# A change to a kernel

A Trainium2 kernel in Tile. Each change is traced through the code before it is run; then its result is given, and at the end why.

## The inputs

From the reference program:

~~~python
D_MODEL = 1024
BATCH = 1
SEQ = 256
DEPTH = 2
PL_DIM = 256
EPS = 1e-6
A_WIDTH = 512
A_GROUPS = 8
CONV_W = 3
SB_HEADS = 8
SB_HEAD_DIM = 64
SB_WIDTH = SB_HEADS * SB_HEAD_DIM
Q_BLOCK = 128
IN_EVEN = 3 * A_WIDTH + 3 * SB_WIDTH
MIX_EVEN = A_WIDTH + SB_WIDTH
C_WIDTH = 2048
C_GROUPS = 8
C_GROUP_DIM = C_WIDTH // C_GROUPS
CHUNK = 128
N_GROUPS = 4
EXP_PER_GROUP = 8
N_EXPERTS = N_GROUPS * EXP_PER_GROUP
TOP_K = 2
D_EXPERT = 256
N_EVEN = (DEPTH + 1) // 2
N_ODD = DEPTH // 2
kernel_name = "hybrid_conv_stickbreak_gmlp_hmoe"
_drawn_inputs = setup_inputs
def setup_inputs(seed: int = 0) -> dict:
    key = jax.random.key(seed)
    ks = jax.random.split(key, 24)
    D = D_MODEL
    return {
        "x": _nrm(ks[0], (BATCH, SEQ, D), 1.0),
        "p": _nrm(ks[1], (DEPTH, BATCH, SEQ, PL_DIM), 1.0),
        "norm_mix": _gain(ks[2], (DEPTH, D)),
        "norm_ffn": _gain(ks[3], (DEPTH, D)),
        "norm_pl": _gain(ks[4], (DEPTH, D)),
        "final_norm": _gain(ks[5], (D,)),
        "w_in_even": _nrm(ks[6], (N_EVEN, D, IN_EVEN), D ** -0.5),
        "conv_w_even": _nrm(ks[7], (N_EVEN, CONV_W, A_WIDTH), CONV_W ** -0.5),
        "w_out_even": _nrm(ks[8], (N_EVEN, MIX_EVEN, D), MIX_EVEN ** -0.5),
        "w_in_odd": _nrm(ks[9], (N_ODD, D, 2 * C_WIDTH), D ** -0.5),
        "g_v_odd": _gain(ks[10], (N_ODD, C_WIDTH)),
        "w_s_odd": _nrm(ks[11], (N_ODD, C_GROUPS, CHUNK, CHUNK), CHUNK ** -0.5),
        "b_s_odd": 1.0 + _nrm(ks[12], (N_ODD, C_GROUPS, CHUNK), 0.02),
        "w_out_odd": _nrm(ks[13], (N_ODD, C_WIDTH, D), C_WIDTH ** -0.5),
        "router_c": _nrm(ks[14], (DEPTH, D, N_GROUPS), D ** -0.5),
        "router_c_b": _nrm(ks[15], (DEPTH, N_GROUPS), 0.01),
        "router_f": _nrm(ks[16], (DEPTH, D, N_EXPERTS), D ** -0.5),
        "router_f_b": _nrm(ks[17], (DEPTH, N_EXPERTS), 0.01),
        "moe_w1": _nrm(ks[18], (DEPTH, N_EXPERTS, D, D_EXPERT), D ** -0.5),
        "moe_w3": _nrm(ks[19], (DEPTH, N_EXPERTS, D, D_EXPERT), D ** -0.5),
        "moe_w2": _nrm(ks[20], (DEPTH, N_EXPERTS, D_EXPERT, D), D_EXPERT ** -0.5),
        "w_pe": _nrm(ks[21], (DEPTH, PL_DIM, D), PL_DIM ** -0.5),
        "w_pg": _nrm(ks[22], (DEPTH, D, D), D ** -0.5),
    }
def setup_inputs(seed=0):
    import zlib
    import numpy as np
    out = dict(_drawn_inputs(seed))
    spreads = {}
    factors = {'norm_pl': 34.405,
     'final_norm': 7.271,
     'g_v_odd': 25.588,
     'b_s_odd': 17.959,
     'router_c_b': 24.66,
     'router_f_b': 3.669}
    for name, (base, spread) in spreads.items():
        noise = np.random.default_rng([zlib.crc32(name.encode()), seed]).standard_normal(out[name].shape)
        drawn = base * np.exp(spread * noise) if base else spread * noise
        out[name] = __import__('jax').numpy.asarray(drawn.astype(out[name].dtype))
    for name, factor in factors.items():
        out[name] = (out[name] * factor).astype(out[name].dtype)
    return out
~~~

## The kernel

This version passes the check below. Parts that the changes do not touch are left out, as marked.

~~~python
from contextlib import ExitStack
import concourse.bass as bass
import concourse.tile as tile
from concourse import mybir
from concourse.bass import ds
F32 = mybir.dt.float32
F32R = mybir.dt.float32r
BF16 = mybir.dt.bfloat16
I32 = mybir.dt.int32
AF = mybir.ActivationFunctionType
ALU = mybir.AluOpType
AX = mybir.AxisListType
P = 128
T = 256
D = 1024
KD = 8
EPS = 1e-6
NG = 4
EPG = 8
NQ = 8
CAP = 32
NE = 32
DE = 256
# ... lines 24 to 32 stand in the diff
AHEAD = 2
OVER_AT = 5
REST_AT = 3
WARM = 28
GAP_WARM = 40
PE_AT = 4
ALIGN = 64
FFN_C, PL_C, MIX_C, NCOL = 28, 44, 60, 68
EVEN_ENG = "aadaad"
def body(tc, x, p, norm_mix, norm_ffn, norm_pl, final_norm,
# ... lines 43 to 49 left out
    cp = ctx.enter_context(tc.tile_pool(name="cp", bufs=1))
    rawp = ctx.enter_context(tc.tile_pool(name="rawp", bufs=BUFS))
    ap_ = ctx.enter_context(tc.tile_pool(name="actp", bufs=2))
    sp_ = ctx.enter_context(tc.tile_pool(name="smallp", bufs=2))
    pp = ctx.enter_context(tc.tile_pool(name="pp", bufs=2, space=bass.MemoryType.PSUM))
    def f(a):
        return a.bitcast(F32)
    def psum(name, tag="mm", dt=F32):
        n = 1024 if tag == "y" else 512
        return pp.tile([P, n], dt, name=name, tag=tag)
    def big(name, shape, dt=F32):
        return rawp.tile(shape, dt, name=name, tag="raw")
    act_tag = {"rbc": "ST", "rows": "ST", "grows": "ST", "jp": "S"}
    def carve(name, *widths):
        t, o, views = big(name, [P, 2048]), 0, []
        for w in widths:
            views.append(t[:, o:o + w])
            o += w
        return views
    def act(name, shape, dt=F32):
        return ap_.tile(shape, dt, name=name, tag=act_tag.get(name, name),
                        bufs=1 if name == "junk" else 2)
    pairs = ("gts", "ss", "rstd", "msq")
    def small(name, shape, dt=F32):
        return sp_.tile(shape, dt, name=name, tag=name, bufs=2 if name in pairs else 1)
    loads, units = [], []
    pos = {"load": 0, "split": 0, "take": 0, "hold": HOLD[0]}
    raws = {}
    done = {}
    def add_unit(srcs, eng="a", pieces=None, col=None):
        loads.append(srcs)
        width = sum(src.shape[1] * src.shape[2] for src, _ in srcs)
        units.append((width, eng, pieces or max(MIX_PIECES, len(srcs)), col))
    def emit_loads():
        while (pos["load"] < len(loads)
               and len(raws) + 2 * len(done) + 1 + SPARE + pos["hold"] <= BUFS):
            i = pos["load"]
            raw = rawp.tile([P, 2048], F32, name="raw", tag="raw")
            for src, o in loads[i]:
                a, b = src.shape[1], src.shape[2]
                nc.sync.dma_start(raw[:, o:o + a * b].rearrange("p (a b) -> p a b", b=b), src)
            raws[i] = raw
            pos["load"] += 1
    def split_pieces(i, apart=False):
        width, eng, pieces, col = units[i]
        wh = rawp.tile([P, 2048], F32R, name="wh", tag="raw")
        wl = rawp.tile([P, 2048], F32R, name="wl", tag="raw")
        raw = raws.pop(i)
        done[i] = (wh, wl)
        def hi(j):
            c = slice(j * width // pieces, (j + 1) * width // pieces)
            if col is not None:
                nc.scalar.activation(wh[:, c], raw[:, c], AF.Copy, scale=cols[:, col + j:col + j + 1])
            elif eng == "a":
                nc.scalar.copy(wh[:, c], raw[:, c])
            else:
                nc.vector.tensor_copy(wh[:, c], raw[:, c])
        def lo(j):
            c = slice(j * width // pieces, (j + 1) * width // pieces)
            if col is not None:
                nc.vector.scalar_tensor_tensor(wl[:, c], raw[:, c], cols[:, col + j:col + j + 1],
                                               f(wh[:, c]), op0=ALU.mult, op1=ALU.subtract)
            else:
                nc.vector.tensor_tensor(wl[:, c], raw[:, c], f(wh[:, c]), op=ALU.subtract)
# ... lines 114 to 119 left out
    def ahead(n=None, between=None):
        while pos["split"] < min(pos["take"] + (AHEAD if n is None else n), len(units)):
            if units[pos["split"]][1] is None:
                pos["split"] += 1
                continue
            for i, pc in enumerate(split_pieces(pos["split"])):
# ... lines 126 to 129 left out
            pos["split"] += 1
# ... lines 131 to 133 left out
    def take(b, defer=False, keep=False):
        i = pos["take"]
        ahead(1 if defer else AHEAD + 1)
        pos["take"] += 1
# ... lines 138 to 142 left out
    def take_raw(n, b):
        first = pos["take"]
        pos["take"] += n
        pos["split"] = max(pos["split"], pos["take"])
# ... lines 147 to 153 left out
    def col_chunk(w, c0, parts=1, **kw):
        v = w[:, c0:c0 + 256].rearrange("(k p) n -> p k n", p=P)
        n = KD // parts
# ... lines 157 to 167 left out
    def moe_units(li):
# ... lines 169 to 171 left out
        for q in range(NQ):
            four(moe_w1, q, KD)
# ... lines 174 to 177 left out
            four(moe_w3, q, KD)
# ... lines 179 to 212 left out
    h = cp.tile([P, 2, D], F32, name="h")
    grows = act("grows", [8, P])
    rows = act("rows", [NCOL, P])
    nc.sync.dma_start(h[:, 0], x[0, 0:P, :])
    nc.sync.dma_start(grows, norm_mix[0].rearrange("(j c) -> j c", c=P))
    nc.sync.dma_start(h[:, 1], x[0, P:T, :])
    emit_loads()
    ones_b = cp.tile([P, P], BF16, name="ones_b")
    nc.vector.memset(ones_b, 1.0)
    mhalf = cp.tile([P, 2], F32, name="mhalf")
    nc.vector.memset(mhalf, -0.5)
    pone = small("pone", [P, 1])
    nc.vector.memset(pone, 1.0)
    nc.gpsimd.tensor_tensor(pone, pone, mhalf[:, 0:1], op=ALU.pow)
    jp = act("jp", [P, P])
    nc.gpsimd.iota(jp, pattern=[[1, P]], base=0, channel_multiplier=-1,
                   allow_small_or_imprecise_dtypes=True)
    ident = cp.tile([P, P], F32, name="ident")
    nc.vector.tensor_scalar(ident, jp, 0.0, None, op0=ALU.is_equal)
    ident_b = cp.tile([P, P], BF16, name="ident_b")
    nc.vector.tensor_copy(ident_b, ident)
    negmask = cp.tile([P, P], BF16, name="negmask")
    nc.vector.tensor_scalar(negmask, jp, 0.0, NEG, op0=ALU.is_le, op1=ALU.mult)
    negtri = cp.tile([P, P], F32R, name="negtri")
    nc.vector.tensor_scalar(negtri, jp, 0.0, -1.0, op0=ALU.is_le, op1=ALU.mult)
    negones = cp.tile([P, P], F32R, name="negones")
    nc.vector.tensor_scalar(negones, jp, 0.0, -1.0, op0=ALU.mult, op1=ALU.add)
    upper_b = cp.tile([P, P], BF16, name="upper_b")
    nc.vector.tensor_scalar(upper_b, jp, 0.0, None, op0=ALU.is_gt)
    causal = cp.tile([P, P], F32, name="causal")
    nc.vector.tensor_scalar(causal, jp, 0.0, None, op0=ALU.is_ge)
    slots = cp.tile([P, CAP], F32, name="slots")
    nc.gpsimd.iota(slots, pattern=[[1, CAP]], base=-1000, channel_multiplier=0,
                   allow_small_or_imprecise_dtypes=True)
    own = cp.tile([P, 2, EPG], F32, name="own")
    nc.gpsimd.iota(own, pattern=[[-4 * CAP, 2], [CAP, EPG]], base=0, channel_multiplier=-1,
                   allow_small_or_imprecise_dtypes=True)
    low = small("low", [P, 2, EPG])
    nc.vector.tensor_scalar(low, own, float(-CAP), None, op0=ALU.is_gt)
    nc.vector.scalar_tensor_tensor(own, own, 0.0, low, op0=ALU.is_le, op1=ALU.mult)
    thr = cp.tile([P, 8, 8], F32, name="thr")
    nc.gpsimd.iota(thr, pattern=[[-1, 8], [1, 8]], base=0, channel_multiplier=0,
                   allow_small_or_imprecise_dtypes=True)
    nc.vector.tensor_scalar(thr, thr, 0.0, -1e-37, op0=ALU.is_lt, op1=ALU.mult)
    for c0, g in ((FFN_C, norm_ffn), (PL_C, norm_pl), (MIX_C, norm_mix[1:2, :])):
        n = 8 * g.shape[0]
        nc.gpsimd.dma_start(rows[c0:c0 + n, :], g.rearrange("l (j c) -> (l j) c", c=P))
    gffn = cp.tile([P, 2, KD], F32, name="gffn")
    nc.gpsimd.dma_start(gffn, norm_ffn.rearrange("l (p k) -> p l k", k=KD))
    cp.tile([P, ALIGN // 4], F32, name="pad")
    nc.gpsimd.dma_start(rows[0:12, :], conv_w_even[0].rearrange("i (j c) -> (i j) c", c=P))
    nc.gpsimd.dma_start(rows[12:28, :], g_v_odd[0].rearrange("(j c) -> j c", c=P))
    gcols = cp.tile([P, 8], F32, name="gcols")
    cols = cp.tile([P, NCOL], F32, name="cols")
    conv_c, gv_c = 0, 12
    def make_cols(dst, src, n, warm=0):
        tpc = psum("tpc", "tp")
        for _ in range(warm):
            nc.tensor.matmul(tpc[:, 128:256], ones_b, ones_b, start=True, stop=True)
        nc.tensor.transpose(tpc[:, 0:n], src, ident[0:n, 0:n])
        nc.vector.tensor_copy(dst, tpc[:, 0:n])
    def router_operands(li):
        wr = cp.tile([P, KD, 36], F32, name=f"wr{li}", tag="wr")
        nc.gpsimd.dma_start(wr[:, :, 0:NG], router_c[li].rearrange("(k p) n -> p k n", p=P))
        nc.gpsimd.dma_start(wr[:, :, NG:36], router_f[li].rearrange("(k p) n -> p k n", p=P))
        br = cp.tile([P, 36], F32, name=f"br{li}", tag="br", bufs=2)
# ... lines 279 to 281 left out
    class Norm:
        def __init__(self):
            self.ss = small("ss", [P, 2, 2])
            self.r = None
        def square(self, tt, n):
            c = slice(n * 512, (n + 1) * 512)
            junk = act("junk", [P, 512], BF16)
            nc.scalar.activation(junk, h[:, tt, c], AF.Square, scale=1.0 / 32.0,
                                 accum_out=self.ss[:, tt, n:n + 1])
        def rstd(self, tts=(0, 1)):
            if self.r is None:
                self.r = small("rstd", [P, 2])
            s = slice(tts[0], tts[-1] + 1)
            rstd_of(self.r[:, s], self.ss[:, s, 0], self.ss[:, s, 1])
            return self.r
        def rows(self):
            ps = psum("rb", "tp")
            for tt in range(2):
                nc.tensor.transpose(ps[:, tt * P:(tt + 1) * P],
                                    self.r[:, tt:tt + 1].to_broadcast([P, P]), ident)
            rb = act("rbc", [P, T])
            nc.vector.tensor_copy(rb, ps[:, 0:T])
            return rb
    def rstd_of(r, a, b):
        e = small("msq", [P, 2])[:, 0:a.shape[1]]
        nc.vector.scalar_tensor_tensor(e, a, EPS, b, op0=ALU.add, op1=ALU.add)
        nc.gpsimd.tensor_tensor(r, e, mhalf[:, 0:a.shape[1]], op=ALU.pow)
    def turned(tt, n):
        tp = psum("tp", "tp")
        for j in range(4):
            k = 4 * n + j
            nc.tensor.transpose(tp[:, j * P:(j + 1) * P], h[:, tt, k * P:(k + 1) * P], ident)
        return tp.rearrange("p (k t) -> p k t", t=P)
    def turn(tt, n, hi, lo, col=None):
        tv = turned(tt, n)
        dh = hi[:, 4 * n:4 * n + 4, tt * P:(tt + 1) * P]
        if col is not None:
            xt = big("xt", [P, 4, P])
            g = cols[:, col + 4 * n:col + 4 * n + 4].unsqueeze(2).to_broadcast([P, 4, P])
# ... lines 321 to 327 left out
    def proj_cols(xH, xL, first=False):
# ... lines 329 to 331 left out
        for c in range(2):
            s = slice(c * P, (c + 1) * P)
            o = ps[:, c * T:(c + 1) * T]
            seqs.append([[(o, w[:, k, s], xx[:, k, :]) for k in range(KD)]
                         for w, xx in ((wh, xH), (wh, xL), (wl, xH))])
        if first:
            seq = [m for i in range(3) for k in range(KD) for m in (seqs[0][i][k], seqs[1][i][k])]
        else:
            seq = [m for c in range(2) for i in range(3) for m in seqs[c][i]]
        for i, (o, w, xx) in enumerate(seq):
            st = i == 0 or (not first and i == 3 * KD)
            nc.tensor.matmul(o, w, xx, start=st, stop=True if first else i % (3 * KD) == 3 * KD - 1,
                             skip_group_check=first)
        return ps.rearrange("p (c t) -> p c t", t=T)
    def proj_rows(xH, xL, tag="mm", hook=None, mid=None):
        pss = [psum("pr", tag)[:, 0:512] for _ in range(2)]
# ... lines 348 to 356 left out
    def rows_part(ps, xH, xL, wh, wl, i, tt, c, between=None):
# ... lines 358 to 360 left out
    def out_acc(ps, ys, first, last, after=None, more=0):
        ahead(1 if last else AHEAD + 1 + more)
        wh, wl = take(D, True)
        for n in range(2):
            c = slice(n * 512, (n + 1) * 512)
            for tt in range(2):
                s = slice(tt * P, (tt + 1) * P)
                mm3(ps[tt][:, c], [(yH[:, s], yL[:, s]) for yH, yL in ys],
# ... lines 369 to 371 left out
    def add_h(ps, tt, n):
        c = slice(n * 512, (n + 1) * 512)
        nc.vector.tensor_tensor(h[:, tt, c], h[:, tt, c], ps, op=ALU.add)
# ... lines 375 to 377 left out
    def permuted(xc, tt):
        nc.scalar.copy(xc[:, tt], h[:, tt, :].rearrange("t (p k) -> t k p", k=KD))
    def finish_mixer(li, ops, ys, nxt, wr):
        pos["hold"] = MOE_HOLD[0]
        g = cols[:, FFN_C + 8 * li:FFN_C + 8 * li + 8].unsqueeze(2).to_broadcast([P, KD, 36])
        nc.vector.tensor_tensor(wr, wr, g, op=ALU.mult)
        hT = big("hT", [P, KD, T])
        lps = psum("lps", "mm")
        def logits(tt, n):
            for k in range(4 * n, 4 * n + 4):
                nc.tensor.matmul(lps[:, tt * 64:tt * 64 + 36], hT[:, k, tt * P:(tt + 1) * P],
                                 wr[:, k, :], start=(tt == 0 and k == 0), stop=True,
                                 skip_group_check=True)
        def after(tt, n):
            add_h(ops[tt][:, n * 512:(n + 1) * 512], tt, n)
            if n == 0 or tt == 0:
                nxt.square(tt, n)
            if (tt, n) == (0, 1):
                turn_plain(0, 0, hT)
# ... lines 397 to 402 stand in the diff
        nxt.rstd()
        logits(0, 0)
        turn_plain(1, 1, hT)
        xc = big("xc", [P, 2, KD, P])
        for tt in range(2):
            permuted(xc, tt)
        logits(1, 0)
# ... lines 410 to 412 left out
        for _ in range(GAP_WARM):
            nc.tensor.matmul(wps[:, 0:P], ones_b, ones_b, start=True, stop=True)
        return lps, xc
    def bt(a):
        return a.unsqueeze(1).to_broadcast([P, 2, T])
    def even_mixer(norm, late_loads):
        xH = big("xTH", [P, KD, T], F32R)
        xL = big("xTL", [P, KD, T], F32R)
        nc.scalar.activation(small("warm", [P, 1]), mhalf[:, 0:1], AF.Square)
        make_cols(gcols, grows, 8, WARM)
        xps = [psum("xps", t)[:, 0:512].rearrange("p (k a t) -> p k a t", a=2, t=P)
               for t in ("y", "y", "tp", "tp")]
        for tt in range(2):
            for k in range(KD):
                nc.tensor.transpose(xps[k // 2][:, k % 2, tt, :], h[:, tt, k * P:(k + 1) * P],
                                    ident)
        first = split_pieces(0, apart=True)
        pos["split"] = 1
        def view(a):
            return a.rearrange("p (a t) -> p a t", t=P)
        for n in range(2):
            norm.square(0, n)
        for k in range(KD):
# ... lines 436 to 453 stand in the diff
        make_cols(cols, rows, NCOL)
        rb = norm.rows()
        nc.vector.scalar_tensor_tensor(qk[:, 0, 0:2, :], ps, 0.125, bt(rb), op0=ALU.mult,
                                       op1=ALU.mult)
        ps = proj_cols(xH, xL)
        nc.vector.scalar_tensor_tensor(qk[:, 0, 2:4, :], ps, 0.125, bt(rb), op0=ALU.mult,
                                       op1=ALU.mult)
        rb2 = act("rbc", [P, T])
        nc.vector.tensor_tensor(rb2, rb, rb, op=ALU.mult)
        for i in range(2):
            ps = proj_cols(xH, xL)
# ... lines 465 to 471 stand in the diff
        yL = big("yL", [P, 8, T], F32R)
        zs, sps, xs = {}, {}, {}
        def att_z(hp):
            z = pp.tile([P, 2, 512], F32, name="z", tag="y")
            rows = [slice(i * 64, (i + 1) * 64) for i in range(2)]
            for i, rr in enumerate(rows):
                nc.tensor.matmul(z[:, i, 0:256], qk[rr, 1, hp, 0:P], qk[rr, 0, hp, :], start=True,
                                 stop=True)
            for i, rr in enumerate(rows):
                nc.tensor.matmul(z[:, i, 256:384], qk[rr, 1, hp, P:T], qk[rr, 0, hp, P:T],
                                 start=False, stop=True, skip_group_check=True)
            for i in range(2):
                for c in (0, 256):
                    nc.tensor.matmul(z[:, i, c:c + P], ident_b, negmask, start=False, stop=True,
                                     skip_group_check=True)
            zs[hp] = z
        def att_soft(hps):
            att = big("att", [P, 2, 2, 384])
            for i, hp in enumerate(hps):
                sps[hp] = att[:, i]
                nc.scalar.activation(sps[hp], zs[hp][:, :, 0:384], AF.Abs)
            ahead(3)
            for hp in hps:
                nc.scalar.activation(sps[hp], sps[hp], AF.Exp, scale=-1.0)
            for hp in hps:
                nc.scalar.activation(sps[hp], sps[hp], AF.Ln, bias=1.0)
            for hp in hps:
                nc.vector.scalar_tensor_tensor(sps[hp], zs[hp][:, :, 0:384], 0.0, sps[hp],
                                               op0=ALU.max, op1=ALU.add)
                x = rawp.tile([P, 2048], F32R, name="spx", tag="raw")
                xs[hp] = [x[:, j * 768:j * 768 + 768].rearrange("p (i t) -> p i t", i=2)
                          for j in range(2)]
                nc.scalar.copy(xs[hp][0], sps[hp])
                nc.vector.tensor_tensor(xs[hp][1], sps[hp], f(xs[hp][0]), op=ALU.subtract)
        def att_sum(hp):
            z = zs[hp]
            for i in range(2):
                for x in xs[hp]:
                    nc.tensor.matmul(z[:, i, 0:384], negtri, x[:, i], start=False, stop=True,
                                     skip_group_check=True)
                for x in xs[hp]:
                    nc.tensor.matmul(z[:, i, 128:256], negones, x[:, i, 256:384], start=False,
                                     stop=True, skip_group_check=True)
            nc.scalar.activation(sps[hp], z[:, :, 0:384], AF.Exp)
        def att_av(hp):
            aT = sps[hp]
            yb = psum("yb", "tp")[:, 0:T]
            for tt, c in ((0, slice(0, T)), (1, slice(P, T))):
                for i in range(2):
                    vs = slice(hp * P + i * 64, hp * P + (i + 1) * 64)
                    nc.tensor.matmul(yb[i * 64:(i + 1) * 64, c], v[:, tt, vs],
                                     aT[:, i, c.start + 128 * tt:c.stop + 128 * tt],
# ... lines 524 to 543 stand in the diff
            nc.vector.tensor_tensor(acc, bps, acc, op=ALU.mult)
            nc.scalar.copy(yH[:, 2 * i:2 * i + 2, :], acc)
            nc.vector.tensor_tensor(yL[:, 2 * i:2 * i + 2, :], acc, f(yH[:, 2 * i:2 * i + 2, :]),
                                    op=ALU.subtract)
        for i in range(2):
# ... lines 549 to 562 stand in the diff
            conv_out(bps, acc, i)
        pos["hold"] = HOLD[1]
        ops = [psum("ops", "y") for _ in range(2)]
        nxt = Norm()
        for i, kt in enumerate(EVEN_ORDER):
            ys = [(yH[:, kt + j, :], yL[:, kt + j, :]) for j in range(2)]
            if i < 3:
                out_acc(ops, ys, i == 0, False, more=i == 2)
            if i == 3:
                lps, xc = finish_mixer(0, ops, ys, nxt, late["r"][0])
# ... lines 573 to 578 stand in the diff
            pss = proj_rows(xH, xL, ("mm", "y")[b % 2], hook=hook if b == 0 else None)
            if b == 0:
                r = norm.rstd()
            if b == 1:
                rb = norm.rows()
            if b == 2:
                make_w_sT()
            for tt in range(2):
                nc.scalar.activation(v[tt][:, b, :], pss[tt], AF.Gelu_apprx_tanh,
                                     scale=r[:, tt:tt + 1])
                sq = act("junk", [P, 512], BF16)
# ... lines 590 to 598 stand in the diff
        ss = small("ssv", [P, 2, 2])
        nc.vector.tensor_tensor(ss, ssp[:, :, 0:2], ssp[:, :, 2:4], op=ALU.add)
        rv = small("rv", [P, 2])
        rstd_of(rv, ss[:, :, 0], ss[:, :, 1])
        wms = big("wms", [P, 2, 8, P])
        for c in range(2):
            nc.vector.tensor_scalar(wms[:, c], w_sT, rv[:, c:c + 1], None, op0=ALU.mult)
        def gate(i, u):
            u, gt = u
            gps = psum("gps", "tp").rearrange("p (j t) -> p j t", t=T)
            for j in range(2):
                dt = 2 * i + j
                for c in range(2):
                    vs = slice((dt % 4) * P, (dt % 4) * P + P)
                    nc.tensor.matmul(gps[:, j, c * P:(c + 1) * P], v[c][:, dt // 4, vs],
                                     wms[:, c, i, :], start=True, stop=True)
            for j in range(2):
                dt = 2 * i + j
                bb = b_bc[:, i, :].unsqueeze(1).to_broadcast([P, 2, P])
                nc.vector.scalar_tensor_tensor(
                    gt[:, j, :].rearrange("p (c t) -> p c t", t=P),
# ... lines 620 to 633 stand in the diff
        for i in range(8):
            ys_next = gate(i + 1, u) if i < 7 else None
            if i < 7:
                out_acc(ops, ys, i == 0, False, more=i == 6)
# ... lines 638 to 646 stand in the diff
    def turn_p(ptok):
        pHL = big("pHL", [P, 2, 2, T], F32R)
        pH, pL = pHL[:, 0], pHL[:, 1]
        for tt in range(2):
            tp = psum("tp", "tp")
            for k in range(2):
                nc.tensor.transpose(tp[:, k * P:(k + 1) * P], ptok[:, tt, k::2], ident)
            tv = tp[:, 0:256].rearrange("p (k t) -> p k t", t=P)
# ... lines 655 to 662 left out
        ps = psum("peps", "tp")
        mm3(ps, [(pH[:, j, s], pL[:, j, s]) for j in range(2)],
            [(wh[:, j, n * 512:(n + 1) * 512], wl[:, j, n * 512:(n + 1) * 512])
             for j in range(2)], True, True)
        nc.scalar.copy(pe[:, tt, n * 512:(n + 1) * 512], ps)
    def moe(li, norm, lps, xc, br):
        r = norm.r
        lg = small("lg", [P, 2, 36])
        def bc(a, n):
            return a.unsqueeze(2).to_broadcast([P, 2, n])
        def rank_in(vals, n, tagp):
            d = small(tagp + "d", [P, 2, n, n])
            nc.vector.tensor_tensor(d, vals.unsqueeze(2).to_broadcast([P, 2, n, n]),
                                    vals.unsqueeze(3).to_broadcast([P, 2, n, n]), op=ALU.subtract)
            nc.vector.tensor_tensor(d, d, thr[:, 0:n, 0:n].unsqueeze(1).to_broadcast([P, 2, n, n]),
                                    op=ALU.is_gt)
            rk = small(tagp + "r", [P, 2, n])
            nc.vector.tensor_reduce(rk, d, axis=AX.X, op=ALU.add)
            return rk
        def by_expert(a, b):
            return (a.unsqueeze(2).to_broadcast([P, 2, NG, EPG]),
                    b.unsqueeze(3).to_broadcast([P, 2, NG, EPG]))
        rps = psum("rps", "mm")
        for tt in range(2):
            nc.vector.scalar_tensor_tensor(lg[:, tt], lps[:, tt * 64:tt * 64 + 36], r[:, tt:tt + 1],
                                           br, op0=ALU.mult, op1=ALU.add)
        lc = lg[:, :, 0:NG]
        G = small("G", [P, 2, NG])
        nc.vector.tensor_scalar(G, rank_in(lc, NG, "c"), 0.5, None, op0=ALU.is_lt)
        pr = small("pr", [P, 2, NG, EPG])
        nc.vector.tensor_tensor(pr, lg[:, :, NG:36].rearrange("p a (g e) -> p a g e", e=EPG),
                                G.unsqueeze(3).to_broadcast([P, 2, NG, EPG]), op=ALU.mult)
        lsel = small("lsel", [P, 2, EPG])
        nc.vector.tensor_reduce(lsel, pr.rearrange("p a g e -> p a e g"), axis=AX.X, op=ALU.add)
        rk = rank_in(lsel, EPG, "f")
        Mb = small("Mb", [P, 2, NG, EPG], BF16)
        for tt in range(2):
# ... lines 700 to 703 left out
        for tt in range(2):
            o = rps[:, NE * tt:NE * tt + NE]
            for a in range(tt + 1):
                nc.tensor.matmul(o, ones_b if a < tt else upper_b, Mf[:, a, :],
                                 start=(tt == 0), stop=True, skip_group_check=True)
        for a in range(2):
            nc.tensor.matmul(rps[:, 64:64 + NE], ones_b, Mf[:, a, :], start=False,
                             stop=True, skip_group_check=True)
        rank = rps[:, 0:64].rearrange("p (a e) -> p a e", a=2)
        place = small("place", [P, 2, NE])
        nc.vector.scalar_tensor_tensor(place, Mf, -1000.0, rank, op0=ALU.mult, op1=ALU.add)
        S, xg = {}, {}
        def select(g):
            S[g] = act("S", [P, 2, EPG, CAP])
            for tt in range(2):
                nc.vector.tensor_tensor(
                    S[g][:, tt], place[:, tt, g * EPG:(g + 1) * EPG].unsqueeze(2).to_broadcast(
                        [P, EPG, CAP]),
                    slots.unsqueeze(1).to_broadcast([P, EPG, CAP]), op=ALU.is_equal)
            S[g] = S[g].rearrange("p a e s -> p a (e s)")
        def gather(g, k0, n, tag, c0=0, c1=256):
            if k0 == 0 and c0 == 0:
                xg[g] = big("xg", [P, KD, 256])
            m = c1 - c0
            ps = psum("gat", tag)[:, 0:n * m].rearrange("p (k t) -> p k t", t=m)
            for k in range(n):
                for tt in range(2):
                    nc.tensor.matmul(ps[:, k], xc[:, tt, k0 + k, :], S[g][:, tt, c0:c1],
                                     start=(tt == 0), stop=(tt == 1))
            nc.vector.tensor_tensor(xg[g][:, k0:k0 + n, c0:c1], ps,
                                    gffn[:, li, k0:k0 + n].unsqueeze(2).to_broadcast([P, n, m]),
                                    op=ALU.mult)
        select(0)
        gather(0, 0, 4, "y", 0, P)
        gather(0, 4, 4, "y", 0, P)
        mc, m1 = small("mc", [P, 2]), small("m1", [P, 2])
        nc.vector.tensor_reduce(mc, lc, axis=AX.X, op=ALU.max)
        nc.vector.tensor_reduce(m1, lsel, axis=AX.X, op=ALU.max)
        ec = small("ec", [P, 2, NG])
        nc.vector.tensor_tensor(ec, lc, bc(mc, NG), op=ALU.subtract)
# ... lines 744 to 746 left out
        nc.scalar.activation(small("warm", [P, 1]), mhalf[:, 0:1], AF.Silu)
        nc.vector.scalar_tensor_tensor(lsel, rk, 1.5, lsel, op0=ALU.is_lt, op1=ALU.mult)
        zf = small("zf", [P, 2])
        nc.vector.tensor_reduce(zf, lsel, axis=AX.X, op=ALU.add)
        zc = small("zcs", [P, 2])
        nc.vector.tensor_reduce(zc, ec, axis=AX.X, op=ALU.add)
        nc.vector.tensor_tensor(zf, zf, zc, op=ALU.mult)
        rz = small("rz", [P, 2])
# ... lines 755 to 757 left out
        comb = cp.tile([P, 2, NG, EPG + 1], F32, name="comb", tag="comb")
        nc.vector.tensor_tensor(comb[:, :, :, 0:EPG], *by_expert(lsel, G), op=ALU.mult)
        nc.vector.tensor_copy(comb[:, :, :, EPG], bc(r, NG))
        over = cp.tile([P, 2, NE], F32, name="over", tag="over")
        for tt in range(2):
            nc.vector.scalar_tensor_tensor(
                over[:, tt].rearrange("p (g e) -> p g e", e=EPG),
                rank[:, tt].rearrange("p (g e) -> p g e", e=EPG), float(CAP),
                comb[:, tt, :, 0:EPG], op0=ALU.is_ge, op1=ALU.mult)
        cmi = small("cmi", [P, NE + 1], I32)
        nc.vector.tensor_copy(cmi[:, 0:NE], rps[:, 64:64 + NE])
        cmax = small("cmax", [P, 1])
        nc.vector.tensor_reduce(cmax, rps[:, 64:64 + NE], axis=AX.X, op=ALU.max)
        nc.vector.tensor_copy(cmi[:, NE:NE + 1], cmax)
        def up(w, q, ws, by):
# ... lines 773 to 775 left out
            for e0 in range(0, 4, by):
                for k in range(KD):
                    for e in range(e0, e0 + by):
                        c = (q % 2) * P + e * CAP
                        nc.tensor.matmul(ps[e * CAP:(e + 1) * CAP, :], x[:, k, c:c + CAP],
                                         ts[e][:, k, :], start=(k == 0), stop=(k == KD - 1))
                drop_raw(first + e0, by)
            return ps
        def places(q):
            c = slice((q % 2) * P, (q % 2 + 1) * P)
            s = S[q // 2]
# ... lines 787 to 790 left out
            for tt in range(2):
                nc.tensor.transpose(ps[:, 128 + tt * P:128 + (tt + 1) * P], s[:, tt, c], ident)
            gt = small("gts", [P, 2])
            nc.vector.tensor_copy(gt[:, 1:2], ps[:, EPG:EPG + 1])
            nc.vector.scalar_tensor_tensor(small("gjunk", [P, EPG]), ps[:, 0:EPG], 1.0,
                                           own[:, q % 2, :], op0=ALU.mult, op1=ALU.mult,
                                           accum_out=gt[:, 0:1])
            st = act("ST", [P, T], F32R)
            nc.scalar.copy(st, ps[:, 128:128 + T])
            return gt, st
        def silu(ps, gt):
            sl = act("sl", [P, DE])
            nc.scalar.activation(sl, ps, AF.Silu, scale=gt[:, 1:2])
            return sl
        def hidden(sl, ps):
            he = act("he", [P, DE])
            nc.vector.tensor_tensor(he, sl, ps, op=ALU.mult)
            return he
        def turn_hidden(he, gs=None):
            tp = psum("htp", "tp")
            for j in range(2):
                nc.tensor.transpose(tp[:, j * P:(j + 1) * P], he[:, j::2], ident)
# ... lines 813 to 816 left out
        def down(gs, after=None):
# ... lines 818 to 832 left out
        def weigh(ps, gt, n, o):
            c = slice(n * 512, (n + 1) * 512)
            nc.scalar.activation(o[:, 0, c], ps[:, c], AF.Copy, scale=gt[:, 0:1])
            nc.vector.scalar_tensor_tensor(o[:, 1, c], ps[:, c], gt[:, 0:1], f(o[:, 0, c]), op0=ALU.mult,
# ... lines 837 to 844 left out
        def overflow():
            cnt = nc.values_load(cmi[0:1, NE:NE + 1], min_val=0, max_val=T)
            with tc.If(cnt > CAP):
                xT = big("xov", [P, KD, T])
                tmp = big("tov", [P, 8, DE])
                for k in range(KD):
                    ps = psum("xop", "tp")[:, 0:T]
                    for tt in range(2):
                        nc.tensor.transpose(ps[:, tt * P:(tt + 1) * P], xc[:, tt, k, :], ident)
                    nc.scalar.activation(xT[:, k, :], ps, AF.Copy,
                                         scale=gffn[:, li, k:k + 1])
                with tc.For_i(0, NE, 1) as ei:
                    def whole(w, k):
                        t = rawp.tile([P, 2048], F32, name="wo", tag="raw")
# ... lines 859 to 862 left out
                    w1, w3, w2 = whole(moe_w1, KD), whole(moe_w3, KD), whole(moe_w2, 2)
                    for tt in range(2):
                        hp = psum("hps", "mm")
                        for i, wt in enumerate((w1, w3)):
                            for k in range(KD):
                                nc.tensor.matmul(hp[:, i * DE:(i + 1) * DE],
                                                 xT[:, k, tt * P:(tt + 1) * P], wt[:, k, :],
                                                 start=(k == 0), stop=(k == KD - 1))
                        sl, he = tmp[:, 4 * tt], tmp[:, 4 * tt + 1]
                        nc.scalar.activation(sl, hp[:, 0:DE], AF.Silu, scale=r[:, tt:tt + 1])
                        nc.vector.scalar_tensor_tensor(he, sl, over[:, tt, ds(ei, 1)],
                                                       hp[:, DE:2 * DE], op0=ALU.mult,
                                                       op1=ALU.mult)
                        gT = turn_hidden(he, tmp[:, 4 * tt + 2].rearrange("p (j t) -> p j t", j=2))
# ... lines 877 to 887 left out
        def down_out(q, gs, pl):
            ps = down(gs)
            o = big("o", [P, 2, D], F32R)
# ... lines 891 to 894 left out
        pos["hold"] = MOE_HOLD[4]
        pl, gs = {}, None
        for q in range(NQ):
            p1 = up(1, q, take_raw(4, DE), 4)
            if q == PE_AT - 1:
                pos["hold"] = MOE_HOLD[1]
# ... lines 901 to 903 left out
            if q > 0:
                gs = turn_hidden(he)
                down_out(q - 1, gs, pl.pop(q - 1))
            if q == PE_AT:
                pe = big("pe", [P, 2, D])
# ... lines 909 to 914 left out
            he = hidden(sl, p3)
# ... lines 916 to 920 left out
            if q % 2 == 1 and q // 2 < NG - 1:
                select(q // 2 + 1)
                for k0 in range(0, KD, 2):
                    gather(q // 2 + 1, k0, 2, "tp")
            if q == OVER_AT:
                pos["hold"] = MOE_HOLD[2]
            if q == OVER_AT + 1:
                overflow()
                pos["hold"] = MOE_HOLD[3]
                emit_loads()
        pos["hold"] = HOLD[2]
        gs = turn_hidden(he)
        oF = big("oF", [P, D])
        gt, st = pl.pop(NQ - 1)
# ... lines 935 to 937 left out
        def after(ps, n):
            c = slice(n * 512, (n + 1) * 512)
            nc.scalar.activation(oF[:, c], ps[:, c], AF.Copy, scale=gt[:, 0:1])
            if n == 0:
                first.extend(split_pieces(pos["split"], apart=True))
                pos["split"] += 1
# ... lines 944 to 953 left out
        xH = big("xTH", [P, KD, T], F32R)
        xL = big("xTL", [P, KD, T], F32R)
        pss = [sums(0, 0), sums(1, 0)]
        add_h(pss[0], 0, 0)
        nxt.square(0, 0)
# ... lines 959 to 962 left out
        nxt.square(1, 0)
# ... lines 964 to 967 left out
        def rest():
            pss.append(sums(1, 1))
            for tt in range(2):
                add_h(pss[2 + tt], tt, 1)
                nxt.square(tt, 1)
            nxt.rstd()
        return pe, nxt, xH, xL, rest
    def per_layer(norm, pe, xH, xL, rest, turn_next=None):
        nxt = Norm()
        if turn_next is None:
            hg = big("hg", [P, 2, D])
            g = big("grow", [P, D])
# ... lines 980 to 987 left out
        def sigmoid(ps, tt, gt):
            nc.scalar.activation(gt, ps, AF.Sigmoid, scale=r[:, tt:tt + 1])
            return gt
        def gated(gt, tt, c):
            nc.vector.tensor_tensor(gt, gt, pe[:, tt, c], op=ALU.mult)
            nc.vector.tensor_tensor(h[:, tt, c], h[:, tt, c], gt, op=ALU.add)
        def quarters(pss, n, piece=None):
            gts = carve("gts", 512, 512)
# ... lines 996 to 999 left out
            for tt in range(2):
# ... lines 1001 to 1004 left out
                nxt.square(tt, n)
# ... lines 1006 to 1008 left out
        r = norm.r
        nc.scalar.activation(small("warm", [P, 1]), mhalf[:, 0:1], AF.Sigmoid)
        if turn_next is not None:
            quarters(pss, 0)
            pss = proj_rows(xH, xL, "y", hook=hook1)
            (piece,) = split_pieces(pos["split"], apart=True)
            pos["split"] += 1
# ... lines 1016 to 1020 left out
        sq = small("ss3", [P, 3])
        rr = small("rfin", [P, 2])
        cs = [(0, 0, 512), (1, 0, 256), (1, 256, 512)]
        pss = []
        for j, (tt, c0, c1) in enumerate(cs):
# ... lines 1026 to 1028 left out
        gts = carve("gts", 512, 256, 256)
# ... lines 1030 to 1041 left out
        for j, (tt, c0, c1) in enumerate(cs):
# ... lines 1043 to 1047 left out
            junk = act("junk", [P, 512], BF16)
            nc.scalar.activation(junk[:, 0:c1 - c0], h[:, tt, o], AF.Square, scale=1.0 / 32.0,
                                 accum_out=sq[:, j:j + 1])
            nc.vector.tensor_tensor(hg[:, tt, o], h[:, tt, o], g[:, o], op=ALU.mult)
            if j == 1:
                sigmoid(pss[2], 1, gts[2])
                rstd_of(rr[:, 0:1], nxt.ss[:, 0, 0:1], sq[:, 0:1])
                nc.vector.tensor_tensor(sq[:, 1:2], sq[:, 1:2], nxt.ss[:, 1, 0:1], op=ALU.add)
# ... lines 1056 to 1060 left out
    def load_p(li):
        t = big("ptok", [P, 2, 256])
# ... lines 1063 to 1067 left out
    norm, lps, xc = even_mixer(Norm(), late_loads)
    pe, norm, pxH, pxL, rest = moe(0, norm, lps, xc, late["r"][1])
    xT = {}
    def turn_next(tt, n):
        if not xT:
            xT["h"] = big("xTH1", [P, KD, T], F32R)
            xT["l"] = big("xTL1", [P, KD, T], F32R)
        turn(tt, n, xT["h"], xT["l"], MIX_C)()
    norm = per_layer(norm, pe, pxH, pxL, rest, turn_next)
    wsb = big("wsb", [P, 2, 8, P])
    w_sT, b_bc = wsb[:, 0], wsb[:, 1]
    w_raw = big("w_raw", [P, 8, P])
    nc.gpsimd.dma_start(w_raw, w_s_odd[0].rearrange("g t s -> t g s"))
    nc.gpsimd.dma_start(b_bc.rearrange("p g t -> p (g t)"),
                        b_s_odd.rearrange("o g t -> o (g t)").to_broadcast([P, 1024]))
    wr, br = router_operands(1)
    def make_w_sT():
        for g0 in (0, 4):
            tp = psum("wtp", "tp")
            for k in range(4):
                nc.tensor.transpose(tp[:, k * P:(k + 1) * P], w_raw[:, g0 + k, :], ident)
            nc.vector.tensor_tensor(w_sT[:, g0:g0 + 4, :], tp.rearrange("p (k t) -> p k t", t=P),
                                    causal.unsqueeze(1).to_broadcast([P, 4, P]), op=ALU.mult)
    def hook():
        for t in range(2):
            turn_next(t, 1)
    norm, lps, xc = odd_mixer(norm, xT["h"], xT["l"], w_sT, b_bc, make_w_sT, wr, hook)
    pe, norm, pxH, pxL, rest = moe(1, norm, lps, xc, br)
    per_layer(norm, pe, pxH, pxL, rest)
# ... lines 1097 to 1100 left out
def kernel(**inputs):
# ... lines 1102 to 1107 left out
    for name in _INS:
        a = np.ascontiguousarray(inputs[name])
        arrays[f"in_{name}_dram"] = a
        args.append(nc.dram_tensor(f"in_{name}_dram", a.shape, mybir.dt.from_np(a.dtype),
                                   kind="ExternalInput").ap())
    args.append(nc.dram_tensor("out_0_dram", (1, T, D), F32, kind="ExternalOutput").ap())
# ... lines 1114 to 1117 left out
~~~

## The check

Each version is built for the chip and then run in the instruction-level simulator with its race detector on. The run must end, and the outputs must be finite and agree with the reference within bounds. A version can fail by a data race, a semaphore race, a deadlock, NaN or inf, wrong values, a read of memory that it has not written, or a refusal by the build. The simulator fills memory that was never written with NaN and refuses most reads of bytes that still belong to an earlier tile. Tile gives a tile its slot at its first write; tiles of one tag take their slots in the order in which the code first writes them, while other ready work may be reordered; a deadlock over slots is found when the kernel is built.

## Change 1, to the kernel above

~~~diff
--- before.py
+++ after.py
@@ -24,9 +24,9 @@
 HEADS = 8
 NEG = -1.0e30
 BUFS = 24
-SPARE = 4
-HOLD = (10, 2, 9, 9, 6)
-MOE_HOLD = (-2, 3, 8, 4, -1)
+SPARE = 1
+HOLD = (9, 2, 10, 8, 8, 6, 8)
+MOE_HOLD = (3, 6, 11, 7, 2, 0)
 UP_PIECES = 2
 DOWN_PIECES = 2
 MIX_PIECES = 1
@@ -397,6 +397,7 @@
                 turn_plain(1, 0, hT)
         out_acc(ops, ys, False, True, after)
         done.clear()
+        pos["hold"] = MOE_HOLD[5]
         emit_loads()
         turn_plain(0, 1, hT)
         nxt.square(1, 1)
@@ -436,18 +437,19 @@
             nc.scalar.activation(view(xH[:, k, :]), xps[k // 2][:, k % 2], AF.Copy,
                                  scale=gcols[:, k:k + 1])
         first[0][0]()
+        for n in range(2):
+            norm.square(1, n)
         for k in range(KD):
             if k == 3:
                 first[1][0]()
             nc.vector.scalar_tensor_tensor(view(xL[:, k, :]), xps[k // 2][:, k % 2],
                                            gcols[:, k:k + 1], view(f(xH[:, k, :])),
                                            op0=ALU.mult, op1=ALU.subtract)
+            if k == KD - 2:
+                r = norm.rstd()
         first[0][1]()
         first[1][1]()
         emit_loads()
-        for n in range(2):
-            norm.square(1, n)
-        r = norm.rstd()
         late_loads()
         qk = big("qk", [P, 2, 4, T])
         ps = proj_cols(xH, xL, first=True)
@@ -465,7 +467,8 @@
             nc.vector.tensor_tensor(qk[:, 1, 2 * i:2 * i + 2, :], ps, bt(rb), op=ALU.mult)
         vps = proj_rows(xH, xL)
         ahead()
-        v = big("v", [P, 2, 512])
+        vc = big("vc", [P, 4, 512])
+        v, zc, hs = vc[:, 0:2], *[vc[:, j].rearrange("p (c t) -> p c t", c=2) for j in (2, 3)]
         for tt in range(2):
             nc.scalar.activation(v[:, tt], vps[tt], AF.Copy, scale=r[:, tt:tt + 1])
         yH = big("yH", [P, 8, T], F32R)
@@ -524,20 +527,18 @@
                                      start=(tt == 0), stop=True, skip_group_check=tt == 1)
             nc.scalar.copy(yH[:, 4 + hp, :], yb)
             nc.vector.tensor_tensor(yL[:, 4 + hp, :], yb, f(yH[:, 4 + hp, :]), op=ALU.subtract)
-        def halves(a):
-            return a.rearrange("p (c t) -> p c t", c=2)
-        def conv(gps, hs, zc, acc, i):
-            nc.vector.memset(zc[:, :, 0:2], 0.0)
-            nc.vector.tensor_tensor(zc[:, :, 2:T + 2], gps, hs, op=ALU.mult)
+        def conv(gps, i):
+            nc.vector.tensor_tensor(zc, gps, hs, op=ALU.mult)
+            acc = hs
             for c in range(2):
-                j = 2 * i + c
-                nc.vector.tensor_scalar(acc[:, c], zc[:, c, 0:T], cols[:, conv_c + j:conv_c + j + 1], None,
+                j = conv_c + 2 * i + c
+                nc.vector.tensor_scalar(acc[:, c], zc[:, c], cols[:, j + 8:j + 9], None,
                                         op0=ALU.mult)
-                for w in (1, 2):
-                    nc.vector.scalar_tensor_tensor(acc[:, c], zc[:, c, w:T + w],
-                                                   cols[:, conv_c + 4 * w + j:conv_c + 4 * w + j + 1],
-                                                   acc[:, c],
-                                                   op0=ALU.mult, op1=ALU.add)
+                for w in (1, 0):
+                    o = 2 - w
+                    nc.vector.scalar_tensor_tensor(acc[:, c, o:T], zc[:, c, 0:T - o],
+                                                   cols[:, j + 4 * w:j + 4 * w + 1],
+                                                   acc[:, c, o:T], op0=ALU.mult, op1=ALU.add)
             nc.vector.tensor_tensor(acc, acc, bt(rb), op=ALU.mult)
             return acc
         def conv_out(bps, acc, i):
@@ -549,14 +550,15 @@
             pair = (2 * i, 2 * i + 1)
             for hp in pair:
                 att_z(hp)
+            if i == 1:
+                pos["hold"] = HOLD[4]
             att_soft(pair)
             hps = proj_cols(xH, xL)
-            hs, zc, acc = [halves(a) for a in carve("conv", 2 * T, 2 * T + 4, 2 * T)]
             nc.vector.tensor_tensor(hs, hps, bt(rb2), op=ALU.mult)
             gps = proj_cols(xH, xL)
             for hp in pair:
                 att_sum(hp)
-            acc = conv(gps, hs, zc, acc, i)
+            acc = conv(gps, i)
             bps = proj_cols(xH, xL)
             for hp in pair:
                 att_av(hp)
@@ -573,6 +575,7 @@
         return nxt, lps, xc
     def odd_mixer(norm, xH, xL, w_sT, b_bc, make_w_sT, wr, hook):
         rb = None
+        pos["hold"] = HOLD[6]
         v = [big("v0", [P, 4, 512]), big("v1", [P, 4, 512])]
         ssp = small("ssp", [P, 2, 4])
         for b in range(4):
@@ -590,9 +593,11 @@
                 nc.vector.scalar_tensor_tensor(sq, v[tt][:, b, :], 1.0 / 2048, v[tt][:, b, :],
                                                op0=ALU.mult, op1=ALU.mult,
                                                accum_out=ssp[:, tt, b:b + 1])
-        def proj_u():
+        ug = big("ug", [P, 2, 2, 2, T])
+        yb = big("yb", [P, 2, 2, 2, T], F32R)
+        def proj_u(n):
             ups = proj_cols(xH, xL)
-            u, gt = [a.rearrange("p (c t) -> p c t", c=2) for a in carve("u", 2 * T, 2 * T)]
+            u, gt = ug[:, n % 2, 0], ug[:, n % 2, 1]
             nc.vector.tensor_tensor(u, ups, bt(rb), op=ALU.mult)
             nc.scalar.activation(u, u, AF.Gelu_apprx_tanh)
             return u, gt
@@ -620,14 +625,13 @@
                     gps[:, j, :].rearrange("p (c t) -> p c t", t=P),
                     cols[:, gv_c + dt:gv_c + 1 + dt], bb, op0=ALU.mult, op1=ALU.add)
             nc.vector.tensor_tensor(gt, gt, u, op=ALU.mult)
-            yHL = big("yHL", [P, 2, 2, T], F32R)
-            yH, yL = yHL[:, 0], yHL[:, 1]
+            yH, yL = yb[:, i % 2, 0], yb[:, i % 2, 1]
             nc.scalar.copy(yH, gt)
             nc.vector.tensor_tensor(yL, gt, f(yH), op=ALU.subtract)
             return [(yH[:, j, :], yL[:, j, :]) for j in range(2)]
-        u = proj_u()
+        u = proj_u(0)
         ys = gate(0, u)
-        u = proj_u()
+        u = proj_u(1)
         ops = [psum("ops", "y") for _ in range(2)]
         pos["hold"] = HOLD[3]
         nxt = Norm()
@@ -638,9 +642,9 @@
             else:
                 lps, xc = finish_mixer(1, ops, ys, nxt, wr)
             if i < 6:
-                u = proj_u()
+                u = proj_u(i + 2)
             if i == 5:
-                pos["hold"] = HOLD[4]
+                pos["hold"] = HOLD[5]
                 emit_loads()
             ys = ys_next
         return nxt, lps, xc
~~~

### Trace

1. Diff, in order.
 - Constants: `SPARE` 4→1; `HOLD` grows to seven entries, `MOE_HOLD` to six. They bound the load-ahead into the 24 slots of tag "raw".
 - `finish_mixer`: `pos["hold"] = MOE_HOLD[5]` before `emit_loads()`.
 - `even_mixer`: `norm.square(1, n)` and `norm.rstd()` move earlier (ACT, DVE, Pool; `ss`, `junk`, `msq`, `rstd`).
 - `v` becomes part of `vc` [P,4,512], with `zc` and `hs` in its last two rows; the "conv" carve is gone.
 - `conv`: no zero padding, taps in the order 2, 1, 0, `acc` aliases `hs`.
 - `HOLD[4]` is set at i == 1, `HOLD[6]` at the start of `odd_mixer`, `HOLD[5]` at its i == 5.
 - `odd_mixer`: `ug` and `yb` are fixed double buffers (tag "raw") indexed by n % 2 and i % 2.

2. Indices. The highest used are `HOLD[6]` of seven and `MOE_HOLD[5]` of six. Both exist.

3. Moved squares. `norm.square(1, n)` reads `h[:, 1]`, written by the early `nc.sync.dma_start(h[:, 1], x[0, P:T, :])`. It writes `ss[:, 1, n:n+1]`. `rstd` at k == 6 reads both halves of `ss`, and all four squares precede it in the code. ACT's squares depend on nothing that DVE issues later, so no cycle forms. `r` is assigned before its first use at the `v` copies.

4. Convolution values. Formerly acc[t] = w0·z[t-2] + w1·z[t-1] + w2·z[t], through two zero columns. Now `cols[:, j + 8:j + 9]` supplies w2 for all t. With w = 1, o = 1: `acc[:, c, 1:256]` adds `zc[:, c, 0:255]` times column j+4. With w = 0, o = 2: `acc[:, c, 2:256]` adds `zc[:, c, 0:254]` times column j. For i = 1, c = 1, j = 3 gives columns 11, 7, 3, all within 0..11. The sums are the same apart from rounding.

5. Does `acc = hs` destroy a needed value? `zc = gps * hs` is finished with `hs` before `acc[:, c]` overwrites it, and Tile tracks that overlap. At i = 1 `hs` is rewritten after `conv_out` of i = 0 read `acc`. Each of these products has one PSUM input (`hps` or `gps`). Widths: 4 × 512 × 4 B = 8 KiB, one slot. This holds.

6. `ug` and `yb`: 2·2·2·256 = 2048 elements each, one slot each. `proj_u(i + 2)` writes half i % 2 after `gate(i)` has consumed `u` of that half. `gate(i + 1)` writes `yb` half (i+1) % 2 while `out_acc` reads half i % 2; that half was last read by `out_acc` of i-1, earlier in the code. The dependencies order these accesses.

7. Slots in attention. `emit_loads` tests `len(raws) + 2 * len(done) + 1 + SPARE + pos["hold"] <= BUFS`, so after its last load raws + 2·done ≤ 24 − SPARE − hold. With hold 9 the bound is 14, with hold 8 it is 15. At i = 1 the other live tiles are `xTH`, `xTL`, `qk`, `vc`, `yH`, `yL`, `att` and two `spx`: nine, so 24 in all. Does a further split block for ever? Its `wh` and `wl` need two slots, but the units already split feed matmuls that need no new tile of the tag, and those matmuls release their two slots. That is a stall, not a cycle, as far as the printed lines show; the bodies of `take` and part of `ahead` are left out.

8. Slots at the end of `finish_mixer(0)`. `done.clear()` empties `done`; then hold = `MOE_HOLD[5]` = 0 and `emit_loads()` runs. The loop goes on while len(raws) + 0 + 1 + 1 + 0 ≤ 24, so it loads at len 22 and stops at 23 raws. In the former version the hold was -2 and `SPARE` 4: len + 3 ≤ 24, stopping at 22. Are there 23 loads to issue? Per `q`, `take_raw(4, DE)` for w1 shows four units, each of 8 × 256 = 2048 columns; w3 has its `four` as well, for eight values of `q`. That is 64 units before w2 is counted, so the loads do not run out, taking the moe units to be queued by then, as their placement in `moe_units` suggests.

9. What else needs a slot next? `hT` is live: 23 + 1 = 24, all full once `yH` and `yL` are released. `xc = big("xc", [P, 2, KD, P])` comes next in the tag's order. `hT` is read last by the logits matmuls, which do not need `xc`, so `hT` is released and `xc` takes its slot. The count is 23 raws + `xc` = 24.

10. Then `moe` runs `select(0)` (tag "S", another pool) and `gather(0, 0, 4, "y", 0, P)`, with `xg[g] = big("xg", [P, KD, 256])`: 2048 elements, tag "raw". Its first write is the DVE `tensor_tensor` into `xg[g]`, and it would be the 25th live tile. Which of the 24 can be released?
 - `xc` is read by this and all later gathers, and by `overflow`.
 - A w1 raw is released after `up`'s matmuls and `drop_raw(first + e0, by)`; those matmuls read `x[:, k, c:c + CAP]`, the gathered tokens, hence `xg`.
 - w3 and w2 raws are used later still.
So `xg` waits for a raw, and every raw waits for `xg`.

11. Does the later `pos["hold"] = MOE_HOLD[4]` help? It only limits further loads; the 23 tiles are already issued ahead of `xg` in the tag's order. Former sum: 22 + `xc` + `xg` = 24, exactly full and workable, which agrees with that version passing. The new count is one over.

12. Could `raws` overstate the slots? Entries leave it at `raws.pop(i)` in a split and, for raw units, by dropping after use. The mixer's own units were all split by then, so the 23 entries are unread expert weights, each with a real slot.

13. Weighing. Arithmetic, aliasing and operand rules hold. The fault is the over-full tag: 25 tiles needed for 24 slots at the first expert gather, on every schedule, with no release possible. The build should find a slot deadlock before any value is computed. The remaining doubt lies in the left-out unit list and the bodies of `take` and `take_raw`.

Verdict before the run: it deadlocks (chance of passing: 15 in 100).

### Result

The version deadlocked.

~~~text
DeadlockException: Deadlock detected!
Tile xg_1305 (needed by I-1315, InstTensorTensor from kernel.py::737) is waiting for a slot of tag 'raw' of pool 'rawp' (bufs=24); all of that tag's slots are held by raw_1037, raw_1039, raw_1041, raw_1043, raw_1045, raw_1047, raw_1049, raw_1079, raw_1105, raw_1107, raw_1136, raw_1184, raw_1186, raw_1188, raw_1190, raw_1192, raw_511, raw_637, raw_718, raw_823, raw_825, raw_881, raw_962, xc_1216.
If the tiles on a line above must be live at the same time, raise bufs= for their tag or give some of them another tag.
  line 1118, in kernel: with tile.TileContext(nc) as tc:
~~~

## Trying a fix

Steps 8 to 10 found it: the message's 23 `raw_` tiles plus `xc_1216` fill the 24 slots of 'raw', and `xg_1305` at line 737 is the 25th. `MOE_HOLD[5]` = 0 sets it off; a repair must leave one more slot free, hence 1.

~~~diff
--- before.py
+++ after.py
@@ -27,5 +27,5 @@
 SPARE = 1
 HOLD = (9, 2, 10, 8, 8, 6, 8)
-MOE_HOLD = (3, 6, 11, 7, 2, 0)
+MOE_HOLD = (3, 6, 11, 7, 2, 1)
 UP_PIECES = 2
 DOWN_PIECES = 2
~~~

With hold 1 and `SPARE` 1 the loop stops at 22 raws, so `xc` and `xg` make 24, the total of the version that passed; both layers share the line. Later `MOE_HOLD` sums equal the former ones. The risk is a hidden deadlock at the end of `moe`, where `HOLD[2]` admits more loads, or in `odd_mixer`, where `HOLD[3]`, `HOLD[5]` and `HOLD[6]` admit more loads beside `ug` and `yb`; the printed tiles still seem to fit. Chance of passing: 82 in 100.

The patched version passed the check.

The run confirms that 22 raws leave room for `xc` and `xg`, and that the larger load counts under `HOLD` deadlock nowhere in this build. The patch cures the fault for the check and adds no other ordering; it gives up one tile of the load-ahead after `done.clear()`, and the rest of the change stays. No run tested the other hunks alone, and the patched version was not run on a chip.

## Why change 1 failed

The deciding rule is slot counting, from the code and the message: the loads issued before `xg` in the tag's order that cannot be released until `xg` is written, together with `xc` and `xg`, must fit in `BUFS`. Before the change `SPARE = 4` and `MOE_HOLD[0] = -2` protected these lines: their sum of 2 stopped the loop at 22. The new entry of 0 made the sum 1; the repair's entry of 1 restores 2.

On a chip. The build stops while the instructions are being ordered, so no program exists and nothing reaches a chip.

The trace in hindsight. Steps 8 to 11 decided it and hold. Step 8 took from left-out lines that enough expert loads were queued, and the message's list settles that. Step 10's claim that no raw can be released rested partly on the hidden lines of `up`; the message confirms that all were held. Step 7's doubt over attention slots rested on left-out bodies; the first build was blocked elsewhere, and the patched version passed with those holds unchanged. The first build stopped before any value was computed, so only the patched version's run tested the aliasing of `acc = hs` and the fixed `ug` and `yb` buffers; it passed with both as the change wrote them, which bears out steps 4 to 6.

To carry over. When a change alters how far loads run ahead in a shared slot tag, take the load loop's stopping count at each new hold value (or the smaller count at which the queued loads run out) and add every tile that must be live together with them before any of those loads can be released (`xc` and `xg` here, but not `hT`, which is released first); the sum must not exceed the tag's slots.
